# A change to a kernel

A Trainium2 kernel in raw Bass. Each change is traced through the code before it is run; then its result is given, and at the end why.

## The inputs

From the reference program:

~~~python
D_MODEL = 1024
BATCH = 1
SEQ = 256
DEPTH = 1
EPS = 1e-6
ROPE_THETA = 10000.0
Q_BLOCK = 128
A_HEADS = 8
A_HEAD_DIM = 64
A_WIDTH = A_HEADS * A_HEAD_DIM
MOBA_BLOCK = 256
MOBA_TOPK = 3
B_HEADS = 8
B_NOPE = 64
B_ROPE = 32
B_QK = B_NOPE + B_ROPE
B_V = 64
B_Q_RANK = 384
B_KV_RANK = 256
B_WIDTH = B_HEADS * B_V
D_FF = 4 * D_MODEL
IN_SPLITS = (A_WIDTH, A_WIDTH, A_WIDTH, B_Q_RANK, B_KV_RANK, B_ROPE, D_MODEL, D_MODEL)
IN_WIDTH = sum(IN_SPLITS)
kernel_name = "hybrid_gated_moba_mla_block"
_drawn_inputs = setup_inputs
def setup_inputs(seed: int = 0) -> dict:
    key = jax.random.key(seed)
    ks = jax.random.split(key, 15)
    def dense(k, fan_in, shape):
        return jax.random.normal(k, shape, jnp.float32) * fan_in ** -0.5
    def gain(k, shape):
        return 1.0 + 0.02 * jax.random.normal(k, shape, jnp.float32)
    return {
        "x": jax.random.normal(ks[0], (BATCH, SEQ, D_MODEL), jnp.float32),
        "g_mix": gain(ks[1], (DEPTH, D_MODEL)),
        "w_in": dense(ks[2], D_MODEL, (DEPTH, D_MODEL, IN_WIDTH)),
        "b_gate": 0.02 * jax.random.normal(ks[3], (DEPTH, 2, D_MODEL), jnp.float32),
        "g_cq": gain(ks[4], (DEPTH, B_Q_RANK)),
        "w_q_up": dense(ks[5], B_Q_RANK, (DEPTH, B_Q_RANK, B_HEADS * B_QK)),
        "g_ckv": gain(ks[6], (DEPTH, B_KV_RANK)),
        "w_kv_up": dense(ks[7], B_KV_RANK, (DEPTH, B_KV_RANK, B_HEADS * (B_NOPE + B_V))),
        "w_o_a": dense(ks[8], A_WIDTH, (DEPTH, A_WIDTH, D_MODEL)),
        "w_o_b": dense(ks[9], B_WIDTH, (DEPTH, B_WIDTH, D_MODEL)),
        "w_out": dense(ks[10], D_MODEL, (DEPTH, D_MODEL, D_MODEL)),
        "g_mlp": gain(ks[11], (DEPTH, D_MODEL)),
        "w_ff1": dense(ks[12], D_MODEL, (DEPTH, D_MODEL, D_FF)),
        "w_ff2": dense(ks[13], D_FF, (DEPTH, D_FF, D_MODEL)),
        "g_final": gain(ks[14], (D_MODEL,)),
    }
def setup_inputs(seed=0):
    import zlib
    import numpy as np
    out = dict(_drawn_inputs(seed))
    spreads = {}
    factors = {'g_mix': 8.0, 'b_gate': 8.0, 'g_cq': 8.0, 'g_ckv': 8.0, 'g_mlp': 9.054, 'g_final': 8.278}
    for name, (base, spread) in spreads.items():
        noise = np.random.default_rng([zlib.crc32(name.encode()), seed]).standard_normal(out[name].shape)
        drawn = base * np.exp(spread * noise) if base else spread * noise
        out[name] = jnp.asarray(drawn.astype(out[name].dtype))
    for name, factor in factors.items():
        out[name] = (out[name] * factor).astype(out[name].dtype)
    return out
~~~

## The kernel

This version passes the check below. Parts that the changes do not touch are left out, as marked.

~~~python
from contextlib import ExitStack
import numpy as np
import concourse.bass as bass
from concourse import mybir
F32 = mybir.dt.float32
F32R = mybir.dt.float32r
BF16 = mybir.dt.bfloat16
ALU = mybir.AluOpType
ACT = mybir.ActivationFunctionType
AX_X = mybir.AxisListType.X
P = 128
SEQ, D = 256, 1024
TT = SEQ // P
KT = D // P
A_HEADS, A_DIM = 8, 64
A_WIDTH = A_HEADS * A_DIM
B_HEADS, B_NOPE, B_ROPE, B_V = 8, 64, 32, 64
B_QK = B_NOPE + B_ROPE
Q_RANK, KV_RANK = 384, 256
# ... lines 20 to 23 left out
SCALE_B = float(B_QK) ** -0.5
MASKED = -3.0e38
ROOT_D = float(D) ** 0.5
QUART = 256
HALF = 512
COL_QA, COL_KA, COL_VA = 0, A_WIDTH, 2 * A_WIDTH
COL_CQ = 3 * A_WIDTH
COL_CKV = COL_CQ + Q_RANK
CKV_W = KV_RANK + B_ROPE
COL_GATE = COL_CKV + CKV_W
CQ, CKV, KA, QA, VA, QB0, QB1, KVB0, KVB1, GATE0 = range(10)
NGATE = 2 * D // HALF
CHUNKS = GATE0 + NGATE
SHAPE = {CQ: (Q_RANK, KT), CKV: (CKV_W, KT), KA: (HALF, KT), QA: (HALF, KT), VA: (HALF, KT),
         QB0: (4 * B_QK, 3), QB1: (4 * B_QK, 3), KVB0: (HALF, 2), KVB1: (HALF, 2)}
SHAPE.update({GATE0 + n: (HALF, KT) for n in range(NGATE)})
SLOTS = 4
SLOT_W = 2048
UNITS_OF = {}
# ... lines 43 to 47 left out
U_GATE = UNITS_OF[GATE0][0]
# ... lines 49 to 53 left out
AHEAD = SLOTS - 1
GROUPS = [(path, t, range(h + odd, h + (8 >> t), 2)) for path in range(2) for t in range(TT)
          for h in range(0, 8, 8 >> t) for odd in range(2)]
# ... lines 57 to 61 left out
S_BANK = 4
O_GROUP = [max(g for g in range(NG) if GROUPS[g][:2] == (path, t)) for path in range(2) for t in range(TT)]
T_BANK = (6, 4)
O_BANK = 7
QK_BANK = (7, 4, 5, 6)
# ... lines 67 to 78 stand in the diff
LEFTS = 7 * P
B11, T1, B21, B22, T3, T2, T4 = range(7)
P1, P2, P3, P4, P5, P6, P7 = 5, 2, 1, 6, 0, 3, 7
PRODUCTS = ((P1, A11, B11), (P4, A22, T4), (P7, S3, T3), (P5, S1, T1), (P2, A12, B21), (P6, S2, T2), (P3, S4, B22))
FAST = FF_CHUNKS - 1
def rope_tables(dim):
    half = dim // 2
    inv = np.power(np.float32(ROPE_THETA), -np.arange(half, dtype=np.float32) / np.float32(half))
    ang = np.arange(SEQ, dtype=np.float32)[:, None] * inv.astype(np.float32)[None, :]
# ... lines 88 to 91 left out
def hybrid_block(nc, x, g_mix, w_in, b_gate, g_cq, w_q_up, g_ckv, w_kv_up, w_o_a, w_o_b, w_out,
# ... lines 93 to 101 left out
    with ExitStack() as ctx:
        def sb(name, shape, dt):
            return ctx.enter_context(nc.sbuf_tensor(name, shape, dt))
        def sem(name):
            return ctx.enter_context(nc.semaphore(name))
        raw = sb("raw", [P, SLOTS, SLOT_W], F32)
        whi = sb("whi", [P, SLOTS, SLOT_W], F32R)
        wlo = sb("wlo", [P, SLOTS, SLOT_W], F32R)
        xs = sb("xs", [P, TT, D], F32)
        xT_hi = sb("xT_hi", [P, KT, SEQ], F32R)
        xT_lo = sb("xT_lo", [P, KT, SEQ], F32R)
        lat_hi = sb("lat_hi", [P, 8, SEQ], F32R)
        lat_lo = sb("lat_lo", [P, 8, SEQ], F32R)
        qkT_b = sb("qkT_b", [P, 2, 8, SEQ], F32)
        rows = sb("rows", [P, 4, HALF], F32)
        prob = sb("prob", [P, 4, HALF], F32)
        k_rope = sb("k_rope", [P, TT, B_ROPE], F32)
        k_tmp = sb("k_tmp", [P, 2, B_ROPE], F32)
        tab_a = sb("tab_a", [P, 2, TT, A_DIM], F32)
        tab_b = sb("tab_b", [P, 2, TT, B_ROPE], F32)
        ident = sb("ident", [P, P], F32)
# ... lines 123 to 135 left out
        with ExitStack() as mixer:
            gates = mixer.enter_context(nc.sbuf_tensor("gates", [P, TT, 2 * D], F32))
            v_a = mixer.enter_context(nc.sbuf_tensor("v_a", [P, TT, A_WIDTH], F32))
            v_b = mixer.enter_context(nc.sbuf_tensor("v_b", [P, TT, B_HEADS * B_V], F32))
            qkT_a = mixer.enter_context(nc.sbuf_tensor("qkT_a", [P, 2, 4, SEQ], F32))
# ... lines 141 to 144 left out
        ps = ctx.enter_context(nc.psum_tensor("ps", [P, 8, HALF], F32))
        N_MIX, N_CQ, N_CKV, N_MLP, N_FIN = 0, 2, 4, 6, 8
        R_QA, R_QB = 10, 12
        SSQ_MLP, SSQ_FIN = 6, 10
        cq_rows = gates[:, 1, 0:TT * Q_RANK].rearrange("p (t n) -> p t n", t=TT)
        ckv_rows = gates[:, 1, TT * Q_RANK:TT * (Q_RANK + KV_RANK)].rearrange("p (t n) -> p t n", t=TT)
        g_mlp_row = qkT_b[:, 1, 0:4, :].rearrange("p a b -> p (a b)")
        g_fin_row = qkT_b[:, 1, 4:8, :].rearrange("p a b -> p (a b)")
# ... lines 153 to 158 left out
        left_raw = [rows[:, 2 * p:2 * p + 2, :].rearrange("p a b -> p (a b)") for p in range(2)]
        p1_copy, v_sum, q_sum = t3_raw[:, 0, :], t3_raw[:, 1, :], t24_raw[:, 0, :]
        final_rows = qkT_b[:, 0, :, :].rearrange("p (t a) b -> p t (a b)", t=TT)
# ... lines 162 to 165 left out
        gcol_ready = sem("gcol_ready")
        warm_ready = sem("warm_ready")
        tab_landed = sem("tab_landed")
# ... lines 169 to 175 stand in the diff
        out_stored = sem("out_stored")
        zeroed = sem("zeroed")
        const_ready = sem("const_ready")
        whi_ready = sem("whi_ready")
# ... lines 180 to 182 left out
        x_turned = sem("x_turned")
        xT_hi_done = sem("xT_hi_done")
        xT_lo_done = sem("xT_lo_done")
# ... lines 186 to 192 left out
        latT_hi = sem("latT_hi")
        latT_lo = sem("latT_lo")
        rope_part = sem("rope_part")
# ... lines 196 to 201 stand in the diff
        masked = sem("masked")
        max_ready = sem("max_ready")
        p_ready = sem("p_ready")
# ... lines 205 to 279 left out
        def bcast(ap, n):
            return ap.unsqueeze(1).broadcast_to([P, n, ap.shape[-1]])
        def unit_source(u):
            for c in range(CHUNKS):
                first, n, kts = UNITS_OF[c]
                if first <= u < first + n:
# ... lines 286 to 288 left out
                    if c in (KVB0, KVB1):
                        return w_kv_v[:, :, (c - KVB0) * w:(c - KVB0 + 1) * w]
                    col = {CQ: COL_CQ, CKV: COL_CKV, KA: COL_KA, QA: COL_QA, VA: COL_VA}.get(
                        c, COL_GATE + (c - GATE0) * HALF)
                    return w_in_v[:, k0:k0 + kts, col:col + w]
# ... lines 294 to 305 left out
        def _(sp):
            def load_unit(u):
                s, src = u % SLOTS, unit_source(u)
                dst = raw[:, s, 0:unit_width(u)].rearrange("p (k n) -> p k n", k=src.shape[1])
                if u >= SLOTS:
                    sp.wait_ge(wlo_ready, 2 * (u - SLOTS) + 2)
                sp.dma_start(dst, src).then_inc(raw_landed[s], 16)
            def load_first(u, k0, k1, landed):
                src = unit_source(u)
                dst = raw[:, u, 0:unit_width(u)].rearrange("p (k n) -> p k n", k=src.shape[1])
                sp.dma_start(dst[:, k0:k1, :], src[:, k0:k1, :]).then_inc(landed, 16)
            def load_x(t):
                sp.dma_start(xs[:, t, :], x_v[:, t, :]).then_inc(x_landed[t], 16)
            def ff_slot(j):
                return raw[:, (U_FF + j) % SLOTS, :]
# ... lines 321 to 331 left out
            def load_w2(c, p):
                if c == 1:
                    sp.wait_ge(wlo_ready, 2 * (U_FF + 2 + p) + 2)
                elif c > 1:
                    sp.wait_ge(w2_lo, 4 * (2 * (c - 2) + p) + 4)
                sp.dma_start(ff_slot(2 + p).rearrange("p (f n) -> p f n", f=2),
                             w2_rows(c, p)).then_inc(raw_landed[(U_FF + 2 + p) % SLOTS], 16)
                if 1 <= c < FAST:
                    sp.dma_start(t3_raw[:, p, :], w2_rows(c, p)[:, 0, HALF:D]).then_inc(t3_landed[p], 16)
# ... lines 341 to 349 stand in the diff
                load_unit(u)
            for p in range(2):
                sp.wait_ge(wlo_ready, 2 * (U_FF + p - SLOTS) + 2)
# ... lines 353 to 370 left out
            for n in range(2):
                cols = slice(HALF + n * QUART, HALF + (n + 1) * QUART)
# ... lines 373 to 377 left out
        def _(pool):
            pool.memset(ident[:, :], 0.0).then_inc(zeroed, 1)
# ... lines 380 to 383 left out
            for m in (ident, ident_h):
# ... lines 385 to 395 left out
            def inverse_root(src, dst, w, width, rest=EPS):
                pool.tensor_scalar(var[:, dst:dst + w], src, 1.0 / width, rest, ALU.mult,
# ... lines 398 to 400 left out
                pool.tensor_tensor(rstd[:, dst:dst + w], var[:, dst:dst + w], neg_half[:, 0:w],
# ... lines 402 to 404 left out
            def scaled(src, dst, factor):
                pool.tensor_scalar(rstd[:, dst:dst + TT], rstd[:, src:src + TT], factor, None,
# ... lines 407 to 423 left out
            def sum_blocks(c, p):
# ... lines 425 to 427 left out
                pool.dma_start(raw[:, s, HALF:2 * HALF], rows_of[:, 0, 0:HALF], accum_op=ALU.add)\
# ... lines 429 to 457 left out
        def _(act):
            def copy(dst, src, scale=1.0):
                return nc.scalar.activation(dst, src, ACT.Copy, scale=scale)
            def high(u, h):
                s, w = u % SLOTS, unit_width(u) // 2
                if u == 1:
                    act.wait_ge((first_landed, raw_landed[1])[h], 16)
                elif h == 0:
                    act.wait_ge(raw_landed[s], 16 * (u // SLOTS + 1))
                    if u >= SLOTS:
                        act.wait_ge(*used(u - SLOTS))
                copy(whi[:, s, h * w:(h + 1) * w], raw[:, s, h * w:(h + 1) * w]).then_inc(whi_ready, 1)
            def high_unit(u):
                high(u, 0)
                high(u, 1)
            def squares(src, n, col, junk):
                nc.scalar.activation(junk, src, ACT.Square, accum_out=ssq[:, col:col + 1]).then_inc(ssq_done, 1)
# ... lines 475 to 477 left out
            def qkT_copy(e):
                act.wait_ge(qk_turned, e + 1)
                bank = QK_BANK[e % 4]
                src = ps[:, bank, :].rearrange("p (b s) -> p b s", b=4)
# ... lines 482 to 496 stand in the diff
                    h = 4 * (c - KVB0)
                    copy(v_b[:, t, h * B_V:(h + 4) * B_V].rearrange("p (h n) -> p h n", h=4),
                         src[:, :, B_NOPE:B_NOPE + B_V], r)
                else:
# ... lines 501 to 507 stand in the diff
            act.dma_start(grow[:, :], g_mix[0].rearrange("(k p) -> k p", p=P)).then_inc(gmix_landed, 16)
            act.wait_ge(zeroed, 4)
            nc.scalar.activation(rrow[:, 0, 0:TT], neg_half[:, :], ACT.Exp)
            act.wait_ge(gains_turned, 1)
# ... lines 512 to 547 stand in the diff
                squares(xs[:, t, :], D, N_MIX + t, rows[:, 2 * t:2 * t + 2, :].rearrange("p a b -> p (a b)"))
                high_unit(2 + t)
            high_unit(4)
            act.wait_ge(rstd_done, RSTD_MIX)
            for t in range(TT):
                copy(cq_rows[:, t, :], chunk(CQ, t), rstd[:, N_MIX + t:N_MIX + t + 1]).then_inc(lat_rows, 1)
            act.wait_ge(lat_rows, 2)
            for t in range(TT):
                squares(cq_rows[:, t, :], Q_RANK, N_CQ + t, prob[:, 2 + t, 0:Q_RANK])
            high_unit(5)
            high_unit(6)
            for t in range(TT):
                copy(ckv_rows[:, t, :], chunk(CKV, t)[:, 0:KV_RANK],
# ... lines 561 to 566 left out
            copy(gcol[:, KT:KT + 5], ps[:, GLAT_BANK, 0:5]).then_inc(gcol_ready, 1)
            act.wait_ge(gcol_ready, 2)
            for k in range(5):
                if k % 2 == 0:
                    act.wait_ge(latT, k // 2 + 1)
                copy(lat_hi[:, k, :], ps[:, 4 + k // 2, (k % 2) * SEQ:(k % 2 + 1) * SEQ],
                     gcol[:, KT + k:KT + k + 1]).then_inc(latT_hi, 1)
            high_unit(8)
            high_unit(9)
# ... lines 576 to 581 stand in the diff
            qkT_copy(3)
            for t in range(TT):
                copy(v_a[:, t, :], chunk(VA, t), rstd[:, N_MIX + t:N_MIX + t + 1]).then_inc(act_read, 1)
# ... lines 585 to 589 left out
            qkT_copy(4)
            qkT_copy(5)
            up_both(KVB0)
            high_unit(16)
            qkT_copy(6)
            qkT_copy(7)
            def exps(g):
# ... lines 597 to 601 left out
                for i, h in enumerate(heads):
                    cols = slice(i * keys, (i + 1) * keys)
# ... lines 604 to 613 left out
            def oT_high(j):
                path, t = divmod(j, 2)
                act.wait_ge(pv_done, O_GROUP[j] + 1)
                copy(oT_hi[:, path, :, t * P:(t + 1) * P],
                     ps[:, O_BANK, :].rearrange("p (b s) -> p b s", b=4)).then_inc(oT_hi_done, 1)
            def pT_copy(g):
                act.wait_ge(p_turned, g + 1)
                if g >= 2:
                    act.wait_ge(pv_done, g - 1)
                copy(prob[:, 2 + g % 2, :], ps[:, T_BANK[g % 2], :]).then_inc(pT_ready, 1)
# ... lines 624 to 631 stand in the diff
                if 2 * pair - 1 in O_GROUP:
                    oT_high(O_GROUP.index(2 * pair - 1))
                exps(2 * pair)
                exps(2 * pair + 1)
                high(U_GATE + AHEAD + 1 + pair, 0)
                pT_copy(2 * pair)
                pT_copy(2 * pair + 1)
                high(U_GATE + AHEAD + 1 + pair, 1)
                if pair in (2, 4):
                    tanh_rows(pair // 2 - 1)
            oT_high(3)
            tanh_rows(NGATE - 2)
            high_unit(U_GATE + AHEAD + 1 + PAIRS)
            tanh_rows(NGATE - 1)
            def turned_high(j, done, ready, t, half, scale=1.0):
                act.wait_ge(done, j + 1)
                copy(xT_hi[:, 4 * half:4 * half + 4, t * P:(t + 1) * P],
# ... lines 649 to 658 left out
            def res_squares(i, done, col):
                act.wait_ge(done, i + 1)
                t, n = divmod(i, 2)
                squares(xs[:, t, n * HALF:(n + 1) * HALF], HALF, col + i, prob[:, i, :])
            res_squares(0, res_done, SSQ_MLP)
            res_squares(1, res_done, SSQ_MLP)
            high(30, 0)
            turned_high(0, h_turned, hT_hi, 0, 0)
            turned_high(1, h_turned, hT_hi, 0, 1)
            high(30, 1)
            high(31, 0)
            res_squares(2, res_done, SSQ_MLP)
            high(31, 1)
# ... lines 672 to 682 left out
            def high_w1(c, p):
                s, w = ff_landed(c, p), SLOT_W // 2
                act.wait_ge(u_done, c * 2 + p - 1)
                for h in range(2):
                    copy(whi[:, s, h * w:(h + 1) * w], raw[:, s, h * w:(h + 1) * w]).then_inc(w1_hi, 1)
            def high_blocks(c, p):
                s, w = ff_landed(c, 2 + p), SLOT_W // 2
                act.wait_ge(w2_used, c * 2 + p - 1)
                copy(whi[:, s, w:], raw[:, s, w:]).then_inc(w2_hi, 1)
                act.wait_ge(t1_summed[p], c * 16)
                copy(whi[:, s, 0:w], raw[:, s, 0:w]).then_inc(w2_hi, 1)
            def high_t24(c, p):
                act.wait_ge(t24_ready, c * 2 + p - 1)
                copy(t24_hi[p], t24_raw[:, :, :].rearrange("p a b -> p (a b)")).then_inc(w2_hi, 1)
            def high_t3(c, p):
                act.wait_ge(t3_summed[p], c * 16)
                copy(t3_hi[p], t3_raw[:, p, :]).then_inc(w2_hi, 1)
            def high_last(p):
                s, w = ff_landed(FAST, 2 + p), SLOT_W // 2
                act.wait_ge(w2_used, FAST * 2 + p - 1)
                for h in range(2):
                    copy(whi[:, s, h * w:(h + 1) * w], raw[:, s, h * w:(h + 1) * w]).then_inc(last_hi, 1)
            def relu_square(c, p):
# ... lines 706 to 708 left out
                nc.scalar.activation(rows[:, 2 * p + 1, :], prob[:, p, :], ACT.Square).then_inc(u_sq, 1)
            def lefts_high(c, p):
                act.wait_ge(w2_used, c * 2 + p - 1)
                act.wait_ge(s_part, c * 6 + 3 * p - 3)
                copy(left_hi_of[p][:, 0:LEFTS], left_raw[p][:, 0:LEFTS]).then_inc(left_hi, 1)
            def u_high(p):
                act.wait_ge(u_sq, FAST * 2 + p + 1)
                act.wait_ge(w2_used, FAST * 2 + p - 1)
                copy(left_hi_of[p][:, HALF:], left_raw[p][:, HALF:]).then_inc(uT_hi_done, 1)
# ... lines 718 to 741 left out
            copy(lat_hi[:, 0:4, 0:P], ps[:, 6, :].rearrange("p (b s) -> p b s", b=4)).then_inc(uT_hi_done, 1)
# ... lines 743 to 747 left out
            copy(lat_hi[:, 0:4, P:2 * P], ps[:, 7, :].rearrange("p (b s) -> p b s", b=4)).then_inc(uT_hi_done, 1)
# ... lines 749 to 759 left out
            copy(p1_copy, ps[:, P1, :]).then_inc(p1_read, 1)
# ... lines 761 to 786 left out
        def _(dve):
            def low(u, h):
                s, w = u % SLOTS, unit_width(u) // 2
                dve.wait_ge(whi_ready, 2 * u + h + 1)
                nc.vector.tensor_tensor(wlo[:, s, h * w:(h + 1) * w], raw[:, s, h * w:(h + 1) * w],
                                        whi[:, s, h * w:(h + 1) * w].bitcast(F32),
                                        ALU.subtract).then_inc(wlo_ready, 1)
            def low_unit(u):
                low(u, 0)
                low(u, 1)
# ... lines 797 to 800 left out
            def rotate(src, dst, tab, t, r, heads, dim, tmp_a, tmp_b, done, before):
# ... lines 802 to 807 left out
                cos, sin = bcast(tab[:, 0, t, :], heads), bcast(tab[:, 1, t, :], heads)
                nc.vector.scalar_tensor_tensor(out=a, in0=src, scalar=r, in1=cos, op0=ALU.mult, op1=ALU.mult)
                nc.vector.scalar_tensor_tensor(out=b[:, :, 0:half], in0=src[:, :, half:dim], scalar=r,
                                               in1=sin[:, :, 0:half], op0=ALU.mult, op1=ALU.mult)
                nc.vector.scalar_tensor_tensor(out=b[:, :, half:dim], in0=src[:, :, 0:half], scalar=r,
# ... lines 813 to 816 left out
                nc.vector.tensor_tensor(dst, a, b, ALU.add).then_inc(done, 1)
            def rotate_a(c):
                for t in range(TT):
                    src = chunk(c, t).rearrange("p (h n) -> p h n", h=A_HEADS)
                    col = (N_MIX if c == KA else R_QA) + t
                    slot = 2 * (c - KA) + t
                    rotate(src, rows[:, slot, :].rearrange("p (h n) -> p h n", h=A_HEADS), tab_a, t,
                           rstd[:, col:col + 1], A_HEADS, A_DIM, prob[:, 0, :],
                           prob[:, 1, :], rows_dve, slot)
            def rotate_qb(c):
                for t in range(TT):
                    src = chunk(c, t).rearrange("p (h n) -> p h n", h=4)[:, :, B_NOPE:B_QK]
                    slot = 2 * (c - QB0) + t
                    dve.wait_ge(rows_act, slot + 1)
# ... lines 831 to 873 stand in the diff
            low(1, 1)
            x_low_both(6)
            x_low_both(7)
            for u in range(2, 7):
                low_unit(u)
            dve.wait_ge(tab_landed, 32)
            dve.wait_ge(rstd_done, RSTD_MIX)
            for t in range(TT):
                dve.wait_ge(lat_rows, 3 + t)
                rotate(chunk(CKV, t)[:, KV_RANK:CKV_W].rearrange("p (h n) -> p h n", h=1),
                       k_rope[:, t:t + 1, :], tab_b, t, rstd[:, N_MIX + t:N_MIX + t + 1], 1, B_ROPE,
                       k_tmp[:, 0, :], k_tmp[:, 1, :], krope_done, t)
            low_unit(7)
            dve.wait_ge(gcol_ready, 2)
            for k in range(5):
                dve.wait_ge(latT_hi, min(k // 2 * 2 + 2, 5))
                nc.vector.scalar_tensor_tensor(out=lat_lo[:, k, :],
                                               in0=ps[:, 4 + k // 2, (k % 2) * SEQ:(k % 2 + 1) * SEQ],
                                               scalar=gcol[:, KT + k:KT + k + 1],
                                               in1=lat_hi[:, k, :].bitcast(F32),
                                               op0=ALU.mult, op1=ALU.subtract).then_inc(latT_lo, 1)
            low_unit(8)
            rotate_a(KA)
            low_unit(9)
            low_unit(10)
            dve.wait_ge(rstd_done, RSTD_QA)
            rotate_a(QA)
            low_unit(11)
            low_unit(12)
            low_unit(13)
            dve.wait_ge(rstd_done, RSTD_QB)
            rotate_qb(QB0)
            low_unit(14)
# ... lines 907 to 913 stand in the diff
                keys, n = P * (t + 1), len(heads)
                src = ps[:, S_BANK + g % 2, :].rearrange("p (h k) -> p h k", h=n)
                diag = src[:, :, t * P:keys]
                dve.wait_ge(scored, g // 2 + 1)
                nc.vector.tensor_tensor(diag, diag, bcast(causal[:, :], n), ALU.add).then_inc(masked, 1)
                dve.wait_ge(masked, g + 1)
                nc.vector.tensor_reduce(negmax[:, g, 0:n], src, AX_X, ALU.max, negate=True).then_inc(max_ready, 1)
            def p_scale(g):
                path, t, heads = GROUPS[g]
                keys, n = P * (t + 1), len(heads)
                of = slice(heads[0], heads[-1] + 1, 2)
# ... lines 925 to 929 left out
                nc.vector.tensor_tensor(p, p, r.unsqueeze(2).broadcast_to([P, n, keys]),
# ... lines 931 to 938 left out
            def gate_rows(q):
                for t in range(TT):
                    g = gates[:, t, q * HALF:(q + 1) * HALF]
# ... lines 942 to 949 stand in the diff
                if 2 * pair - 1 in O_GROUP:
                    oT_low(O_GROUP.index(2 * pair - 1))
                p_scale(2 * pair)
                p_scale(2 * pair + 1)
                if pair % 2 == 1:
# ... lines 955 to 960 stand in the diff
            gate_rows(NGATE - 1)
            def gated(i):
                t, n = divmod(i, 2)
# ... lines 964 to 975 left out
                nc.vector.tensor_tensor(rows[:, i, :], prob[:, 0, :], prob[:, 1, :], ALU.add)\
                    .then_inc(m_rows, 1)
            def turned_low(j, hi_done, ready, t, half, scale):
                dve.wait_ge(hi_done, j + 1)
                nc.vector.scalar_tensor_tensor(out=xT_lo[:, 4 * half:4 * half + 4, t * P:(t + 1) * P],
                                               in0=ps[:, 4 + j, :].rearrange("p (b s) -> p b s", b=4),
                                               scalar=scale,
                                               in1=xT_hi[:, 4 * half:4 * half + 4, t * P:(t + 1) * P].bitcast(F32),
                                               op0=ALU.mult, op1=ALU.subtract).then_inc(ready, 1)
            low_unit(25)
# ... lines 986 to 990 left out
            low_unit(26)
            low_unit(27)
            gated(3)
            turned_low(2, mT_hi, mT_lo, 1, 0, 0.5)
            low_unit(28)
            low_unit(29)
# ... lines 997 to 1002 left out
            def h_norm(t):
# ... lines 1004 to 1007 left out
                nc.vector.scalar_tensor_tensor(out=rows[:, 2 * t:2 * t + 2, :].rearrange("p a b -> p (a b)"),
# ... lines 1009 to 1016 left out
            low(30, 0)
# ... lines 1018 to 1205 left out
            for n in range(2):
                cols = slice(HALF + n * QUART, HALF + (n + 1) * QUART)
# ... lines 1208 to 1211 left out
        def _(pe):
            def product(dst, a_hi, a_lo, b_hi, b_lo, start, stop):
                nc.tensor.matmul(dst, a_hi, b_hi, start=start, stop=False)
                nc.tensor.matmul(dst, a_hi, b_lo, start=False, stop=False)
                return nc.tensor.matmul(dst, a_lo, b_hi, start=False, stop=stop)
            def turn(bank, srcs, width, done):
                for b, src in enumerate(srcs):
                    m = nc.tensor.transpose(ps[0:width, bank, b * P:(b + 1) * P], src, ident[:, :])
                m.then_inc(done, 1)
            def blocks(ap, w=P):
                return [ap[:, b * w:(b + 1) * w] for b in range(4)]
            def proj(c, k, row_blocks=range(TT)):
# ... lines 1224 to 1228 left out
                elif k % kts == 0:
                    pe.wait_ge(wlo_ready, 2 * u + (1 if kts % 2 == 0 else 2))
                elif kts % 2 == 0 and k % kts == kts // 2:
# ... lines 1232 to 1236 left out
                up = QB0 <= c <= KVB1
                a_hi, a_lo, k0 = (lat_hi, lat_lo, 0 if c < KVB0 else 3) if up else (xT_hi, xT_lo, 0)
                for t in row_blocks:
                    m = product(ps[:, 2 * (c % 2) + t, 0:w],
                                a_hi[:, k0 + k, t * P:(t + 1) * P], a_lo[:, k0 + k, t * P:(t + 1) * P],
                                whi[:, u % SLOTS, k % kts * w:(k % kts + 1) * w],
# ... lines 1243 to 1247 left out
                    m.then_inc(chunk_half, 1)
            def proj_all(c, start=0, end=None):
                for k in range(start, SHAPE[c][1] if end is None else end):
# ... lines 1251 to 1260 stand in the diff
            def turn_latents():
                pe.wait_ge(lat_rows, 4)
                tiles = [cq_rows[:, :, k * P:(k + 1) * P] for k in range(3)] + \
                        [ckv_rows[:, :, k * P:(k + 1) * P] for k in range(2)]
                turn(4, [tiles[k][:, t, :] for k in (0, 1) for t in range(TT)], P, latT)
                turn(5, [tiles[k][:, t, :] for k in (2, 3) for t in range(TT)], P, latT)
                turn(6, [tiles[k][:, t, :] for k in (4,) for t in range(TT)], P, latT)
            pe.wait_ge(warm_ready, 1)
            for _ in range(WARM_UP):
# ... lines 1270 to 1278 stand in the diff
                    for t in range(TT):
# ... lines 1280 to 1286 stand in the diff
            nc.tensor.transpose(ps[:, G_BANK, 0:KT], grow[:, :], ident[0:KT, 0:KT]).then_inc(gains_turned, 1)
            pe.wait_ge(x_landed[0], 16)
            for k in range(4):
# ... lines 1290 to 1311 stand in the diff
            pe.wait_ge(glat_landed, 32)
            nc.tensor.transpose(ps[:, GLAT_BANK, 0:5], grow_lat[:, :], ident[0:5, 0:5]).then_inc(gains_turned, 1)
            turn_latents()
            proj_all(KA, 6)
            proj_all(QA, 0, 6)
# ... lines 1317 to 1322 stand in the diff
            turn_qk(2)
            turn_qk(3)
            proj_all(VA, 6)
# ... lines 1326 to 1329 left out
            proj_all(KVB0)
            turn_qk(6)
            turn_qk(7)
            proj_all(KVB1)
            def scores(pair):
                path, t, _ = GROUPS[2 * pair]
                keys = P * (t + 1)
                heads = [h for both in zip(GROUPS[2 * pair][2], GROUPS[2 * pair + 1][2]) for h in both]
                if pair == 0:
                    pe.wait_ge(qkT_ready, 11)
                else:
                    pe.wait_ge(pT_ready, 2 * pair)
                if pair == NG // 4:
                    pe.wait_ge(qkT_ready, 12)
                for i, h in enumerate(heads):
                    dst = ps[:, S_BANK + i % 2, i // 2 * keys:(i // 2 + 1) * keys]
# ... lines 1346 to 1348 left out
                    else:
                        q, k = (qkT_b[0:B_QK, w, h, :] for w in range(2))
                    m = nc.tensor.matmul(dst, q[:, t * P:(t + 1) * P], k[:, 0:keys], start=True, stop=True)
                m.then_inc(scored, 1)
            def turn_p(g):
                pe.wait_ge(p_scaled, g + 1)
                if g == 0:
                    pe.wait_ge(qkT_ready, 12)
                elif g % 2 == 0:
                    pe.wait_ge(pT_ready, g - 1)
                turn(T_BANK[g % 2], blocks(prob[:, g % 2, :]), P, p_turned)
            def values(pair):
                path, t, _ = GROUPS[2 * pair]
                pe.wait_ge(pT_ready, 2 * pair + 2)
                if pair == 0:
                    pe.wait_ge(act_read, 2)
                if pair == PAIRS // 2:
                    pe.wait_ge(rows_act, 8)
                if 2 * pair - 1 in O_GROUP:
                    pe.wait_ge(oT_lo_done, O_GROUP.index(2 * pair - 1) + 1)
                v = (v_a, v_b)[path]
                for i in range(len(GROUPS[2 * pair][2])):
                    for kb in range(t + 1):
                        for g in (2 * pair, 2 * pair + 1):
# ... lines 1373 to 1378 left out
            for slot in range(NGATE * KT):
                if slot in (1, 2):
                    turn_qk(6 + 2 * slot)
# ... lines 1382 to 1467 left out
            def mlp_out_last(t, p, n):
# ... lines 1469 to 1471 left out
                for part in range(1 + halves):
                    for f in range(2):
                        w = slice(f * D + n * HALF, f * D + (n + 1) * HALF)
                        bank, cols = ROW_BANK[2 * t + n], slice(0, HALF)
                        if halves:
                            w = slice(w.start + part * QUART, w.start + (part + 1) * QUART)
                            bank, cols = (bank, U_BANK)[part], slice(0, QUART)
# ... lines 1479 to 1489 left out
            def mlp_products(c, p, first=False, end=False):
# ... lines 1491 to 1493 left out
                for bank, a, b in PRODUCTS:
                    if first and bank in ROW_BANK:
                        pe.wait_ge(rows0_read, ROW_BANK.index(bank) + 1)
# ... lines 1497 to 1586 left out
~~~

## The check

Each version is built for the chip and then run in the instruction-level simulator with its race detector on. The run must end, and the outputs must be finite and agree with the reference within bounds. A version can fail by a data race, a semaphore race, a deadlock, NaN or inf, wrong values, a read of memory that it has not written, or a refusal by the build. The simulator fills memory that was never written with NaN and refuses most reads of bytes that still belong to an earlier tile.

## Change 1, to the kernel above

~~~diff
--- before.py
+++ after.py
@@ -67,12 +67,13 @@
 Y_BANK = (2, 0, 2, 0)
 RSTD_COLS = 24
 WARM_UP = 29
-REWARM = 12
-G_BANK = 3
+REWARM = 8
+G_BANK = 1
 GLAT_BANK = 7
 TURNED = tuple((t, k) for t in range(TT) for k in range(4))
-LOWERED = ((0, 0), (0, 1), (1, 0), (1, 1), (0, 2), (1, 2), (0, 3), (1, 3))
-X_BANK = {(0, 0): 4, (0, 1): 5, (1, 0): 6, (1, 1): 7, (0, 2): 2, (0, 3): 2, (1, 2): 3, (1, 3): 3}
+X_BANK = {(0, 0): 4, (0, 1): 5, (0, 2): 2, (0, 3): 3, (1, 0): 6, (1, 1): 7, (1, 2): 4, (1, 3): 4}
+X_COL = {(1, 3): P}
+BOTH_BANK = {4: 5, 6: 2}
 ROW_BANK = (2, 3, 0, 1)
 U_BANK = 4
 S3, S1, S2, S4, A11, A12, A22, A21 = range(8)
@@ -169,7 +170,7 @@
         bias_landed = sem("bias_landed")
         grow_landed = sem("grow_landed")
         k_landed = [sem(f"k_landed{k}") for k in range(3)]
-        k_high = sem("k_high")
+        k_high = [sem(f"k_high{k}") for k in range(2)]
         k_low = sem("k_low")
         first_landed = sem("first_landed")
         raw_landed = [sem(f"raw_landed{s}") for s in range(SLOTS)]
@@ -196,6 +197,8 @@
         rows_dve = sem("rows_dve")
         rows_act = sem("rows_act")
         krope_done = sem("krope_done")
+        krope_turned = sem("krope_turned")
+        krope_spread = sem("krope_spread")
         qk_turned = sem("qk_turned")
         qkT_ready = sem("qkT_ready")
         scored = sem("scored")
@@ -341,9 +344,9 @@
             load_x(0)
             load_first(0, 0, 1, k_landed[0])
             load_first(0, 1, 2, k_landed[1])
-            load_x(1)
             load_first(0, 2, 3, k_landed[2])
             load_first(0, 3, 4, raw_landed[0])
+            load_x(1)
             load_first(1, 0, 2, first_landed)
             load_first(1, 2, 4, raw_landed[1])
             for u in range(2, U_FF):
@@ -482,15 +485,22 @@
                 if e < 4:
                     which, t = 1 - e // 2, e % 2
                     copy(qkT_a[:, which, :, t * P:(t + 1) * P], src).then_inc(qkT_ready, 1)
+                elif e < 8:
+                    c, t = (e - 4) // 2, e % 2
+                    copy(qkT_b[0:B_QK, 0, 4 * c:4 * c + 4, t * P:(t + 1) * P],
+                         src[0:B_QK, :, :]).then_inc(qkT_ready, 1)
                 else:
-                    which, c, t = (e - 4) // 4, (e - 4) % 4 // 2, e % 2
-                    copy(qkT_b[0:B_QK, which, 4 * c:4 * c + 4, t * P:(t + 1) * P],
-                         src[0:B_QK, :, :]).then_inc(qkT_ready, 1)
+                    c, t = (e - 8) // 2, e % 2
+                    for odd in range(2):
+                        m = copy(qkT_b[0:B_NOPE, 1, 4 * c + odd:4 * c + 4:2, t * P:(t + 1) * P],
+                                 src[odd * B_NOPE:(odd + 1) * B_NOPE, 0:2, :])
+                    m.then_inc(qkT_ready, 1)
             def up_rows(c, t):
                 src = chunk(c, t).rearrange("p (h n) -> p h n", h=4)
                 slot = 2 * ((c - QB0) % 2) + t
-                dst = rows[:, slot, 0:4 * B_QK].rearrange("p (h n) -> p h n", h=4)
+                dst = rows[:, slot, 0:4 * B_QK].rearrange("p (h n) -> p h n", h=4)[:, :, 0:B_NOPE]
                 if c >= KVB0:
+                    dst = rows[:, slot, 0:4 * B_NOPE].rearrange("p (h n) -> p h n", h=4)
                     act.wait_ge(qk_turned, 4 + 2 * (c - KVB0) + t + 1)
                     act.wait_ge(rstd_done, RSTD_CKV)
                     r = rstd[:, N_CKV + t:N_CKV + t + 1]
@@ -501,7 +511,7 @@
                     act.wait_ge(qk_turned, 2 * (c - QB0) + t + 1)
                     act.wait_ge(rstd_done, RSTD_QB)
                     r = rstd[:, R_QB + t:R_QB + t + 1]
-                copy(dst[:, :, 0:B_NOPE], src[:, :, 0:B_NOPE], r).then_inc(rows_act, 1)
+                copy(dst, src[:, :, 0:B_NOPE], r).then_inc(rows_act, 1)
             def up_both(c):
                 up_rows(c, 0)
                 up_rows(c, 1)
@@ -512,36 +522,30 @@
             copy(gcol[:, 0:KT], ps[:, G_BANK, 0:KT]).then_inc(gcol_ready, 1)
             act.wait_ge(gcol_ready, 1)
             def x_high(t, k):
-                act.wait_ge(x_turned, TURNED.index((t, k if k < 2 else 3)) + 1)
-                col = k // 2 * (k % 2) * P
+                act.wait_ge(x_turned, TURNED.index((t, 3 if t and k == 2 else k)) + 1)
+                col = X_COL.get((t, k), 0)
                 copy(xT_hi[:, k, t * P:(t + 1) * P], ps[:, X_BANK[t, k], col:col + P],
                      gcol[:, k:k + 1]).then_inc(xT_hi_done, 1)
             def x_high_both(k):
                 act.wait_ge(x_turned, len(TURNED) + k // 2 - 1)
-                copy(xT_hi[:, k, :], ps[:, 2 + k // 2, k % 2 * SEQ:(k % 2 + 1) * SEQ],
+                copy(xT_hi[:, k, :], ps[:, BOTH_BANK[k // 2 * 2], k % 2 * SEQ:(k % 2 + 1) * SEQ],
                      gcol[:, k:k + 1]).then_inc(xT_hi_done, 1)
             def first_high(k):
                 w = slice(k * Q_RANK, (k + 1) * Q_RANK)
                 act.wait_ge((k_landed + [raw_landed[0]])[k], 16)
-                copy(whi[:, 0, w], raw[:, 0, w]).then_inc(k_high if k < 2 else whi_ready, 1)
+                copy(whi[:, 0, w], raw[:, 0, w]).then_inc(k_high[1] if k == 1 else whi_ready, 1)
             x_high(0, 0)
-            first_high(0)
-            x_high(0, 1)
-            first_high(1)
-            x_high(0, 2)
-            x_high(0, 3)
-            x_high(1, 0)
-            x_high(1, 1)
-            first_high(2)
-            x_high(1, 2)
-            x_high(1, 3)
-            first_high(3)
+            for k in range(1, 4):
+                x_high(0, k)
+                first_high(k)
+            for k in range(4):
+                x_high(1, k)
+            high(1, 0)
             x_high_both(4)
             x_high_both(5)
-            high(1, 0)
+            high(1, 1)
             x_high_both(6)
             x_high_both(7)
-            high(1, 1)
             for t in range(TT):
                 act.wait_ge(x_landed[t], 16)
             for t in range(TT):
@@ -576,6 +580,11 @@
             high_unit(10)
             qkT_copy(0)
             qkT_copy(1)
+            act.wait_ge(krope_turned, 1)
+            for t in range(TT):
+                copy(qkT_b[B_NOPE:B_QK, 1, :, t * P:(t + 1) * P],
+                     ps[0:B_ROPE, QK_BANK[2], t * P:(t + 1) * P]
+                     .unsqueeze(1).broadcast_to([B_ROPE, B_HEADS, P])).then_inc(krope_spread, 1)
             high_unit(11)
             high_unit(12)
             qkT_copy(2)
@@ -624,8 +633,8 @@
             up_both(KVB1)
             qkT_copy(8)
             qkT_copy(9)
+            qkT_copy(10)
             high(U_GATE + AHEAD, 0)
-            qkT_copy(10)
             qkT_copy(11)
             high(U_GATE + AHEAD, 1)
             for pair in range(PAIRS):
@@ -831,43 +840,34 @@
                     dst = rows[:, slot, 0:4 * B_QK].rearrange("p (h n) -> p h n", h=4)[:, :, B_NOPE:B_QK]
                     rotate(src, dst, tab_b, t, rstd[:, R_QB + t:R_QB + t + 1], 4, B_ROPE,
                            prob[:, 0, 0:4 * B_ROPE], prob[:, 1, 0:4 * B_ROPE], rows_dve, 4 + slot)
-            def spread_kb(c):
-                for t in range(TT):
-                    slot = 2 * (c - KVB0) + t
-                    dve.wait_ge(qk_turned, 4 + slot + 1)
-                    dst = rows[:, slot, 0:4 * B_QK].rearrange("p (h n) -> p h n", h=4)[:, :, B_NOPE:B_QK]
-                    nc.vector.tensor_copy(dst, bcast(k_rope[:, t, :], 4)).then_inc(rows_dve, 1)
             nc.vector.memset(warm[:, :], 0.0).then_inc(warm_ready, 1)
-            dve.wait_ge(gcol_ready, 1)
             def split_low(k, rows_of, src, hi_done):
                 dve.wait_ge(xT_hi_done, hi_done)
                 nc.vector.scalar_tensor_tensor(out=xT_lo[:, k, rows_of], in0=src, scalar=gcol[:, k:k + 1],
                                                in1=xT_hi[:, k, rows_of].bitcast(F32),
                                                op0=ALU.mult, op1=ALU.subtract).then_inc(xT_lo_done, 1)
             def x_low(t, k):
-                col = k // 2 * (k % 2) * P
+                col = X_COL.get((t, k), 0)
                 split_low(k, slice(t * P, (t + 1) * P), ps[:, X_BANK[t, k], col:col + P],
-                          TURNED.index((t, k if k < 2 else 3)) + 1)
+                          TURNED.index((t, 3 if t and k == 2 else k)) + 1)
             def x_low_both(k):
-                split_low(k, slice(0, SEQ), ps[:, 2 + k // 2, k % 2 * SEQ:(k % 2 + 1) * SEQ],
+                split_low(k, slice(0, SEQ), ps[:, BOTH_BANK[k // 2 * 2], k % 2 * SEQ:(k % 2 + 1) * SEQ],
                           len(TURNED) + k // 2 * 2 - 2)
             def first_low(k):
                 w = slice(k * Q_RANK, (k + 1) * Q_RANK)
-                dve.wait_ge(k_high if k < 2 else whi_ready, k % 2 + 1)
+                dve.wait_ge(*(k_high[k], 1) if k < 2 else (whi_ready, k - 1))
                 nc.vector.tensor_tensor(wlo[:, 0, w], raw[:, 0, w], whi[:, 0, w].bitcast(F32),
                                         ALU.subtract).then_inc(k_low if k < 2 else wlo_ready, 1)
+            dve.wait_ge(k_landed[0], 16)
+            nc.vector.tensor_copy(whi[:, 0, 0:Q_RANK], raw[:, 0, 0:Q_RANK]).then_inc(k_high[0], 1)
+            first_low(0)
+            dve.wait_ge(gcol_ready, 1)
             x_low(0, 0)
-            first_low(0)
-            x_low(0, 1)
-            first_low(1)
-            x_low(1, 0)
-            x_low(1, 1)
-            first_low(2)
-            x_low(0, 2)
-            x_low(1, 2)
-            first_low(3)
-            x_low(0, 3)
-            x_low(1, 3)
+            for k in range(1, 4):
+                x_low(0, k)
+                first_low(k)
+            for k in range(4):
+                x_low(1, k)
             low(1, 0)
             x_low_both(4)
             x_low_both(5)
@@ -907,7 +907,6 @@
             rotate_qb(QB1)
             low_unit(15)
             dve.wait_ge(krope_done, 2)
-            spread_kb(KVB0)
             low_unit(16)
             def row_max(g):
                 path, t, heads = GROUPS[g]
@@ -942,8 +941,7 @@
                     nc.vector.scalar_tensor_tensor(out=g, in0=chunk(GATE0 + q, t),
                                                    scalar=rstd[:, N_MIX + t:N_MIX + t + 1], in1=g,
                                                    op0=ALU.mult, op1=ALU.add).then_inc(gate_lin, 1)
-            spread_kb(KVB1)
-            low_unit(U_GATE + AHEAD)
+            low(U_GATE + AHEAD, 0)
             for pair in range(PAIRS):
                 row_max(2 * pair)
                 row_max(2 * pair + 1)
@@ -955,6 +953,8 @@
                     if pair == 1:
                         dve.wait_ge(bias_landed, 32)
                     gate_rows(pair // 2)
+                if pair == 0:
+                    low(U_GATE + AHEAD, 1)
                 low_unit(U_GATE + AHEAD + 1 + pair)
             oT_low(3)
             low_unit(U_GATE + AHEAD + 1 + PAIRS)
@@ -1251,10 +1251,16 @@
                     proj(c, k)
             def turn_qk(e):
                 slot = e % 4
-                pe.wait_ge(rows_dve, e + 1)
+                if e == 2:
+                    pe.wait_ge(krope_spread, TT)
+                if e < 8:
+                    pe.wait_ge(rows_dve, e + 1)
                 if e >= 4:
                     pe.wait_ge(rows_act, e - 4 + 1)
                     pe.wait_ge(qkT_ready, e - 3)
+                if e >= 8:
+                    turn(QK_BANK[e % 4], blocks(rows[:, slot, :])[0:2], P, qk_turned)
+                elif e >= 4:
                     turn(QK_BANK[e % 4], blocks(rows[:, slot, 0:4 * B_QK], B_QK), B_QK, qk_turned)
                 else:
                     turn(QK_BANK[e % 4], blocks(rows[:, slot, :]), P, qk_turned)
@@ -1270,9 +1276,9 @@
                 nc.tensor.matmul(ps[:, 0, 0:P], warm[:, :], warm[:, :], start=True, stop=True)
             def turn_x(t, k):
                 if k < 4:
-                    bank, col = X_BANK[t, k], k // 2 * (k % 2) * P
+                    bank, col = X_BANK[t, k], X_COL.get((t, k), 0)
                 else:
-                    bank, col = 2 + k // 2, k % 2 * SEQ + t * P
+                    bank, col = BOTH_BANK[k // 2 * 2], k % 2 * SEQ + t * P
                 return nc.tensor.transpose(ps[:, bank, col:col + P], xs[:, t, k * P:(k + 1) * P], ident[:, :])
             def turn_both(k0):
                 for k in (k0, k0 + 1):
@@ -1280,7 +1286,7 @@
                         m = turn_x(t, k)
                 m.then_inc(x_turned, 1)
             def first_rows(t, k):
-                pe.wait_ge(xT_lo_done, LOWERED.index((t, k)) + 1)
+                pe.wait_ge(xT_lo_done, TURNED.index((t, k)) + 1)
                 proj(CQ, k, (t,))
             pe.wait_ge(const_ready, 3)
             pe.wait_ge(gmix_landed, 16)
@@ -1290,22 +1296,20 @@
                 turn_x(0, k).then_inc(x_turned, 1)
             for _ in range(REWARM):
                 nc.tensor.matmul(ps[:, 0, 0:P], warm[:, :], warm[:, :], start=True, stop=True)
-            first_rows(0, 0)
+            for k in range(3):
+                first_rows(0, k)
             pe.wait_ge(x_landed[1], 16)
-            pe.wait_ge(gcol_ready, 1)
             for k in range(4):
                 turn_x(1, k).then_inc(x_turned, 1)
-            first_rows(0, 1)
+            first_rows(0, 3)
+            turn_both(4)
             first_rows(1, 0)
-            turn_both(4)
             first_rows(1, 1)
-            first_rows(0, 2)
+            turn_both(6)
             first_rows(1, 2)
-            turn_both(6)
-            first_rows(0, 3)
             first_rows(1, 3)
             for k in range(4, KT):
-                pe.wait_ge(xT_lo_done, len(LOWERED) + k - 3)
+                pe.wait_ge(xT_lo_done, len(TURNED) + k - 3)
                 proj(CQ, k)
             proj_all(CKV)
             proj_all(KA, 0, 6)
@@ -1317,6 +1321,11 @@
             pe.wait_ge(latT_lo, 2)
             turn_qk(0)
             turn_qk(1)
+            pe.wait_ge(latT_lo, 4)
+            pe.wait_ge(krope_done, 2)
+            for t in range(TT):
+                m = nc.tensor.transpose(ps[0:B_ROPE, QK_BANK[2], t * P:(t + 1) * P], k_rope[:, t, :], ident[:, :])
+            m.then_inc(krope_turned, 1)
             proj_all(QA, 6)
             proj_all(VA, 0, 6)
             pe.wait_ge(latT_lo, 5)
~~~

### Trace

1. The diff in order.
 - Constants: `REWARM` 8, `G_BANK` 1, new `X_BANK`, `X_COL`, `BOTH_BANK`; `LOWERED` is gone.
 - Semaphores: `k_high` becomes a list of two; `krope_turned` and `krope_spread` are new.
 - SP: `load_x(1)` moves after the unit 0 pieces.
 - `qkT_copy`: e >= 8 has its own two-copy form. `up_rows`: packed `rows` for KV.
 - ACT start: new order of `x_high`, `first_high`, `high(1, h)`.
 - ACT: k_rope spread into `qkT_b[64:96, 1]`; `qkT_copy(10)` moves before `high(17, 0)`.
 - DVE: `spread_kb` is gone; DVE makes `whi` piece 0; low order changes; `low(17, 1)` moves into pair 0.
 - PE: `turn_qk` waits and widths, start order, k_rope transposes into bank 5; `gcol_ready` wait removed.

2. Gain column. PE transposes into bank 1, ACT copies it and raises `gcol_ready`. Can PE write bank 1 before that read, now that its wait is removed? X transposes use banks 4, 5, 2, 3, 6, 7; warm matmuls and CQ row 0 use bank 0. Bank 1 is first written by `first_rows(1, 0)`, which waits `xT_lo_done` >= 5. DVE's `x_low(0, 0)` stands behind `dve.wait_ge(gcol_ready, 1)`. The removed wait is carried by that chain.

3. Reused X banks. Before `turn_x(1, k)`, PE has waited for 3 lows: (0,0), (0,1), (0,2). Each low follows its high, so bank 4 is free for (1,2) and (1,3), in columns 0 and 128. Banks 6 and 7 are fresh. Bank 5 for `turn_both(4)` needs (0,1) lowered: `first_rows(0, 3)` waited 4. Bank 2 for `turn_both(6)` needs (0,2) lowered: 6 was waited.

4. Can PE write bank 4 for (1,3) while ACT reads (1,2)? The high waits `TURNED.index((t, 3 if t and k == 2 else k)) + 1` = 8, after both. Could DVE read (1,2) beside ACT's (1,3)? The low also waits `xT_hi_done` 8. For bank 5, both lows wait 8+4-2 = 10, both highs being done; the highs wait `x_turned` 9. For bank 2 the numbers are 12 and 10. No pair meets in a bank.

5. Low counts. DVE order (0,0)..(0,3), (1,0)..(1,3) equals `TURNED`, so `index + 1` names the right low. For k=4 the wait is 8+1 = 9, for k=7 it is 12. CKV then writes banks 2 and 3, after low 12. This holds.

6. Unit 0 weights. DVE waits `k_landed[0]`, copies `whi` piece 0, increments `k_high[0]`; `first_low(0)` waits it, closing the same-engine read that the Trainium skill's Vector engine page calls unsafe without a semaphore. The starred conditional unpacks to (`k_high[k]`, 1) or (`whi_ready`, k-1): k=2 gives 1, k=3 gives 2. ACT gives `k_high[1]` for k=1 and `whi_ready` for 2 and 3. `low(1, 0)` then needs 3, from `high(1, 0)`. `load_unit(4)` waits `wlo_ready` 2, behind every read of raw slot 0. F32R output from DVE is what `wlo` already has, and the residual is taken from the value stored.

7. Does the start deadlock? ACT reaches `x_high(1, 0)` after `first_high(3)`, which needs only a DMA. PE's `first_rows(0, 2)` needs low 3 and the piece lows, supplied by DVE without PE row 1. `high(1, 0)` needs `first_landed` only. No cycle appears. Lines 1224-1228 and 1243-1247, with PE's weight waits and the `chunk_half` condition, are left out. `first_rows(1, 3)` is still the last of the first four.

8. k_rope transposes. PE waits `latT_lo` 4, so DVE has finished k=3 in bank 5; k=4 is in bank 6. `krope_done` 2 covers `k_rope`. In [128,32], out [32,128], bank 5, columns 0:256. ACT waits `krope_turned`, copies partitions 0:32 to 64:96 over eight heads, both starts being multiples of 32. `turn_qk(2)` rewrites bank 5 behind `krope_spread` 2. That wait also orders the SBUF bytes before PE's scores. ACT's wait follows `qkT_copy(1)`, PE's transposes follow `turn_qk(1)`, and DVE made `k_rope` before `low_unit(7)`: no cycle.

9. KV keys. `rows[:, slot, 0:256]` has head h at 64h. Two 128-wide blocks put even heads at partitions 0:64 and odd at 64:128. `4 * c + odd:4 * c + 4:2` gives two heads, matching `src[..., 0:2, :]`. For e=11, c=1, t=1: heads 4,6 then 5,7. Partitions 0:64 are written here and 64:96 in step 8, so all 96 rows of each key are filled. Only the second copy increments; is the first covered? The Trainium skill's Scalar engine queue is strict FIFO, and updates fire at completion, so the later copy's increment stands after the earlier one.

10. Counts. `rows_dve` now ends at 8 (4 + 4), and only e < 8 waits on it in the printed lines. `rows_act` for e=8 is 5: `up_rows(KVB0, 0)` is the fifth. That writer waits `qk_turned` 5, when turn 4 has read slot 0 and its rope columns. `qkT_ready` 11 still means copies 0..10, so banks 4 and 5 are clear for scores. A hidden wait on `rows_dve` above 8 cannot be excluded.

11. Moved `qkT_copy(10)`. It needs `turn_qk(10)` at slot 2, whose needs are `rows_act` 7 and `qkT_ready` 7, both already issued by ACT. PE's slots 0 to 2 use unit 14, lowered before. It does not need unit 17.

12. Moved `low(17, 1)`. With the unit numbering implied by `low_unit(25)` after 24, `U_GATE` = 14 and PE needs the second half of 17 at slot 14. DVE first needs `scored` 1 and exps for pair 0. `scores(0)` stands in lines 1382 onward, left out; six pairs spread over 32 slots, with pair 0's `low_unit(18)` already needed at slot 16, put it early. ACT's exps do not wait for unit 17's low. The DVE increments stay in unit order, so `wlo_ready` 36 keeps its meaning.

13. Weighing. The riskiest new access is the reuse of bank 5 for k_rope, closed by `pe.wait_ge(latT_lo, 4)` before and `pe.wait_ge(krope_spread, TT)` after. No fault is found; what remains is hidden counts in steps 7, 10 and 12. The forecast is that the version runs and agrees.

Verdict before the run: it passes the check (chance of passing: 80 in 100).

### Result

The version passed the check. It also gave the right result on a Trainium2 chip.

## Why change 1 passed

A near version failed with a semaphore race:

~~~text
SemaphoreRace: Activation (I-330) increments semaphore 113:k_high from 1 to 2 and is not ordered after DVE (I-945)'s wait for it >= 1, which can be met by DVE (I-943) (incremented it to 1) and also by this update: on hardware the wait may pass after either.
~~~

From that version to this one:

~~~diff
--- before.py
+++ after.py
@@ -171,5 +171,5 @@
         grow_landed = sem("grow_landed")
         k_landed = [sem(f"k_landed{k}") for k in range(3)]
-        k_high = sem("k_high")
+        k_high = [sem(f"k_high{k}") for k in range(2)]
         k_low = sem("k_low")
         first_landed = sem("first_landed")
@@ -534,5 +534,5 @@
                 w = slice(k * Q_RANK, (k + 1) * Q_RANK)
                 act.wait_ge((k_landed + [raw_landed[0]])[k], 16)
-                copy(whi[:, 0, w], raw[:, 0, w]).then_inc(k_high if k < 2 else whi_ready, 1)
+                copy(whi[:, 0, w], raw[:, 0, w]).then_inc(k_high[1] if k == 1 else whi_ready, 1)
             x_high(0, 0)
             for k in range(1, 4):
@@ -856,9 +856,9 @@
             def first_low(k):
                 w = slice(k * Q_RANK, (k + 1) * Q_RANK)
-                dve.wait_ge(k_high if k < 2 else whi_ready, k % 2 + 1)
+                dve.wait_ge(*(k_high[k], 1) if k < 2 else (whi_ready, k - 1))
                 nc.vector.tensor_tensor(wlo[:, 0, w], raw[:, 0, w], whi[:, 0, w].bitcast(F32),
                                         ALU.subtract).then_inc(k_low if k < 2 else wlo_ready, 1)
             dve.wait_ge(k_landed[0], 16)
-            nc.vector.tensor_copy(whi[:, 0, 0:Q_RANK], raw[:, 0, 0:Q_RANK]).then_inc(k_high, 1)
+            nc.vector.tensor_copy(whi[:, 0, 0:Q_RANK], raw[:, 0, 0:Q_RANK]).then_inc(k_high[0], 1)
             first_low(0)
             dve.wait_ge(gcol_ready, 1)
~~~

The change moves the high copy of unit 0's piece 0 from ACT to DVE: `nc.vector.tensor_copy(whi[:, 0, 0:Q_RANK], raw[:, 0, 0:Q_RANK])`. ACT still copies piece 1. Pieces 0 and 1 are therefore raised by two engines.

The near version kept one `k_high` for both. Its DVE waited for >= 1 in `first_low(0)`. The message says that the DVE update (I-943) can meet this wait, and so can ACT's update (I-330), which is not ordered after the wait. ACT's increment is likely that of `first_high(1)`, the only ACT increment of `k_high` in those lines. It waits for `k_landed[1]`, `gcol_ready` and the x transposes, never for DVE's wait or DVE's copy. If ACT's came first, DVE could pass before its own copy was complete and read `whi` piece 0 too early.

In this version the list `k_high = [sem(f"k_high{k}") for k in range(2)]` gives each piece its own semaphore, and `(k_high[k], 1)` waits on the one that a single copy raises. Before change 1 the shared semaphore held because both increments came from ACT in order, so 1 always meant piece 0. The deciding rule, that an increment ordered neither after a wait nor after the increments that the wait counted must not be able to meet it, fits the message.

The trace in hindsight. Step 6 decided it: `k_high[0]` is raised by DVE alone and `k_high[1]` by ACT alone. It checked the values of the waits (1, 1, 1, 2) and the unpacking, but did not ask what a shared `k_high` would do once two engines raise it.



Steps 7, 10 and 12 rested on left-out lines: PE's weight waits and `chunk_half`, a possible later `rows_dve` wait, and the place of `scores(0)`. The pass settles these in the simulator: no deadlock and no unmet count. The chip gave the right result too. Step 12 also guessed from "six pairs spread over 32 slots" that `scores(0)` comes early; the pass shows only that no deadlock followed.

To carry over. When a change moves one of several increments of a shared semaphore to another engine, check each wait on it: where each increment adds 1, as here, the count names particular writes only while every increment that it does not count is ordered after the wait or after the increments that it counts, so see whether the other engine's increment is ordered in one of these ways or goes to its own semaphore.
